# A change to a kernel

A Trainium2 kernel in raw Bass. Each change is traced through the code before it is run; then its result is given, and at the end why.

## The inputs

From the reference program:

~~~python
D_MODEL = 1024
BATCH = 1
SEQ = 128
DEPTH = 2
DEC_BATCH = 1
DEC_SEQ = 512
PAST_LEN = 128
GRID_W = 64
CHUNK = 128
D_MIX = D_MODEL
D_GMLP = D_MIX // 2
D_MLSTM = D_MIX - D_GMLP
H_GMLP = 4
H_MLSTM = 4
DH = D_MLSTM // H_MLSTM
CONV_K = 3
N_KEYS = 128
N_EXPERTS = N_KEYS * N_KEYS
PEER_HEADS = 8
PEER_TOPK = 16
D_KEY = 256
D_HALF = D_KEY // 2
N_GATES = 4 * H_MLSTM
D_IN = 2 * D_GMLP + 4 * D_MLSTM + N_GATES
SPLITS = [D_GMLP, 2 * D_GMLP, 2 * D_GMLP + 2 * D_MLSTM, 2 * D_GMLP + 3 * D_MLSTM, 2 * D_GMLP + 4 * D_MLSTM]
EPS = 1e-6
kernel_name = 'hybrid_gmlp_mlstm_peer_diffusion_step'
_drawn_inputs = setup_inputs
def setup_inputs(seed: int = 0) -> dict:
    key = jax.random.key(seed)
    ks = jax.random.split(key, 24)
    nrm = lambda k, shape, s: s * jax.random.normal(k, shape, jnp.float32)
    f_off = jnp.linspace(3.0, 6.0, H_MLSTM)
    z_off = jnp.zeros((H_MLSTM,), jnp.float32)
    gate_off = jnp.stack([z_off, f_off, z_off, f_off])
    return {
        'x_prompt': nrm(ks[0], (BATCH, SEQ, D_MODEL), 1.0),
        'x_sample': nrm(ks[1], (DEC_BATCH, DEC_SEQ, D_MODEL), 1.0),
        'state_C': nrm(ks[2], (DEC_BATCH, DEPTH, 2, H_MLSTM, DH, DH), DH ** -0.5),
        'state_n': nrm(ks[3], (DEC_BATCH, DEPTH, 2, H_MLSTM, DH), 1.0),
        'state_m': nrm(ks[4], (DEC_BATCH, DEPTH, 2, H_MLSTM), 0.5),
        'c': nrm(ks[5], (DEC_BATCH, D_MODEL), 1.0),
        'c_ctx': nrm(ks[6], (D_MODEL,), 1.0),
        'w_mod': nrm(ks[7], (DEPTH, D_MODEL, 6 * D_MODEL), 0.5 * D_MODEL ** -0.5),
        'b_mod': nrm(ks[8], (DEPTH, 6 * D_MODEL), 0.02),
        'w_in': nrm(ks[9], (DEPTH, D_MODEL, D_IN), D_MODEL ** -0.5),
        'b_gate': gate_off[None] + nrm(ks[10], (DEPTH, 4, H_MLSTM), 0.1),
        'conv_w': nrm(ks[11], (DEPTH, CONV_K, CONV_K, 2 * D_MLSTM), 0.3),
        'w_s': nrm(ks[12], (DEPTH, H_GMLP, CHUNK, CHUNK), CHUNK ** -0.5),
        'b_s': 1.0 + nrm(ks[13], (DEPTH, H_GMLP, CHUNK), 0.1),
        'mlstm_norm_w': 1.0 + nrm(ks[14], (DEPTH, D_MLSTM), 0.05),
        'w_out': nrm(ks[15], (DEPTH, D_MIX, D_MODEL), D_MIX ** -0.5),
        'peer_wq': nrm(ks[16], (DEPTH, D_MODEL, PEER_HEADS * D_KEY), D_MODEL ** -0.5),
        'peer_keys': nrm(ks[17], (DEPTH, PEER_HEADS, 2, N_KEYS, D_HALF), D_HALF ** -0.5),
        'peer_u': nrm(ks[18], (DEPTH, N_EXPERTS, D_MODEL), D_MODEL ** -0.5),
        'peer_v': nrm(ks[19], (DEPTH, N_EXPERTS, D_MODEL), 0.5),
        'final_norm_w': 1.0 + nrm(ks[20], (D_MODEL,), 0.05),
    }
def setup_inputs(seed=0):
    import zlib
    import numpy as np
    out = dict(_drawn_inputs(seed))
    spreads = {}
    factors = {'state_C': 4.438, 'state_n': 4.2, 'state_m': 6.365, 'mlstm_norm_w': 4.339}
    for name, (base, spread) in spreads.items():
        noise = np.random.default_rng([zlib.crc32(name.encode()), seed]).standard_normal(out[name].shape)
        drawn = base * np.exp(spread * noise) if base else spread * noise
        out[name] = __import__('jax').numpy.asarray(drawn.astype(out[name].dtype))
    for name, factor in factors.items():
        out[name] = (out[name] * factor).astype(out[name].dtype)
    return out
~~~

## The kernel

This version passes the check below. Parts that the changes do not touch are left out, as marked.

~~~python
from contextlib import ExitStack
import concourse.bass as bass
from concourse import mybir
F32 = mybir.dt.float32
U32 = mybir.dt.uint32
ALU = mybir.AluOpType
ACT = mybir.ActivationFunctionType
AX = mybir.AxisListType
P = 128
D = 1024
KD = D // P
SAMPLE_TILES = 4
TILES = SAMPLE_TILES + 1
CTX = TILES - 1
T = TILES * P
NS = SAMPLE_TILES * P
DEPTH = 2
GRID_W = 64
HEADS = 4
DH = 128
R = 2 * HEADS
ROWS = 64
D_G = 512
D_IN = 2 * D_G + 4 * D_G + 4 * HEADS
N_KEYS = 128
N_EXPERTS = N_KEYS * N_KEYS
PH = 8
TOPK = 16
EPS = 1e-6
LOWEST = -3.0e38
DENSE = 3
ND = DENSE * P
GATHERED = (3, 4)
XB, XA = 32, 16
X0 = XB + XA
NX = ND - X0
PARTS, SHARES = P // XB, P // XA
MOVED = 2 * P - X0
USLOTS, VSLOTS = 8, 8
OCT = 8
KEPT = P // 2
GW = NX - KEPT
FIRST_AT, NEXT_AT = 0, 24
SLOTS = 80
HIDDEN = TOPK - P // SHARES
BUNITS = P // PARTS // TOPK
ROUNDS = (0, 1, 1 + BUNITS, 1 + BUNITS + PH, 1 + BUNITS + 2 * PH)
# ... lines 48 to 54 stand in the diff
def up_to(n, share):
    return sum(share[m % 4] for m in range(n))
BY_VECTOR = [2 + OCT - BY_SCALAR[m] - BY_POOL[m] for m in range(4)]
def gathered_done(j):
    begun = HIDDEN + BY_STEP * max(0, min(j, STEADY) - 1)
    steps = range(STEADY, N_KEYS - 1)
    load = lambda s: 2 if s - NEXT_AT in HEAVY else 5
    return begun + (2 * UNITS * TOPK - HIDDEN - BY_STEP * (STEADY - 1)) * sum(load(s) for s in steps if s < j) // sum(load(s) for s in steps)
def rows_before(u, k):
    return u * TOPK + k - HIDDEN
def gathered_op(q):
    p, r = (q + TOPK) // (2 * TOPK), (q + TOPK) % (2 * TOPK)
    if p == 0:
        return "dot", 0, r - TOPK
    if p == UNITS:
        return "add", UNITS - 1, r
    if r == 0 or (r % 2 and r < 2 * TOPK - 1):
        return "dot", p, (r + 1) // 2
    return "add", p - 1, (r - 1) // 2
VA = DH + 1
class Lane:
    def __init__(self, eng, own):
        self.eng, self.own, self.sent, self.settled = eng, own, {}, {}
    def do(self, ins, sem=None):
        sem = self.own if sem is None else sem
        ins.then_inc(sem, 1)
        self.sent[sem.name] = (sem, self.sent.get(sem.name, (sem, 0))[1] + 1)
        return ins
    def settle(self):
        for name, (sem, n) in self.sent.items():
            if self.settled.get(name) != n:
                self.eng.wait_ge(sem, n)
                self.settled[name] = n
def build(nc, io):
    ctx = ExitStack()
# ... lines 90 to 97 left out
    with ctx:
# ... lines 99 to 158 left out
        w_u, w_o = carve(big, 21504, KD, D_G), carve(big, 25600, KD, D_G)
# ... lines 160 to 201 left out
        hot1 = carve(big, 21504, HOTS, OCT, P)
        hot2 = carve(big, 21504 + HOTS * OCT * P, HOTS, OCT, P)
# ... lines 204 to 251 left out
        for l in range(DEPTH):
# ... lines 253 to 262 left out
            s_w = [sem(f"w_{n}") for n in ("qk", "v", "vs", "u", "o", "out_a", "out_b", "q0", "q1")]
# ... lines 264 to 288 left out
            s_pe = sem("projections_copied")
# ... lines 290 to 339 left out
            NPROJ = 4 * TILES
# ... lines 341 to 346 left out
            def mix_sync(sp):
# ... lines 348 to 354 left out
                if first:
                    mod_weights(0)
                    sp.dma_start(x_res[:, 0:SAMPLE_TILES, :], io["x_sample"].rearrange("a (t p) d -> p (a t) d", p=P)).then_inc(s_in, 16)
# ... lines 358 to 361 left out
                sp.dma_start(w_qk, win[:, :, 2 * D_G:4 * D_G]).then_inc(s_w[0], 16)
# ... lines 363 to 371 left out
                sp.dma_start(w_v, win[:, :, 4 * D_G:5 * D_G]).then_inc(s_w[1], 16)
                sp.dma_start(w_vs, win[:, :, D_G:2 * D_G]).then_inc(s_w[2], 16)
# ... lines 374 to 377 left out
                sp.dma_start(w_u, win[:, :, 0:D_G]).then_inc(s_w[3], 16)
                sp.dma_start(w_o, win[:, :, 5 * D_G:6 * D_G]).then_inc(s_w[4], 16)
# ... lines 380 to 390 left out
                sp.dma_start(w_out[:, 0:KD // 2, :], io["w_out"][L].rearrange("a (k p) n -> p (a k) n", p=P)[:, 0:KD // 2, :]).then_inc(s_w[5], 16)
                sp.wait_ge(s_mix, HEADS)
                sp.dma_start(both(c_st[3])[:, :, 1, 0:DH], states[:, HEADS:R, :]).then_inc(s_cl, 16)
                sp.wait_ge(s_pp, NPROJ)
                sp.dma_start(w_out[:, KD // 2:KD, :], io["w_out"][L].rearrange("a (k p) n -> p (a k) n", p=P)[:, KD // 2:KD, :]).then_inc(s_w[6], 16)
# ... lines 396 to 403 left out
                sp.dma_start(wq[0], wpq[:, :, 0:D]).then_inc(s_w[7], 16)
                sp.wait_ge(s_yt, 2 * TILES)
                sp.dma_start(wq[1], wpq[:, :, D:2 * D]).then_inc(s_w[8], 16)
# ... lines 407 to 414 left out
            def mix_tensor(pe):
# ... lines 416 to 475 left out
                pe.wait_ge(s_w[0], 16)
# ... lines 477 to 492 left out
                def project(i, w):
                    t = i % TILES
                    if i == 0:
                        pe.wait_ge(s_conv, KD - 1 if first else 5)
                    if i >= 2:
                        pe.wait_ge(s_pe, i - 1)
                    if t == 0:
                        pe.wait_ge(s_w[1 + i // TILES], 16)
                    for k in range(KD):
                        last = pe.matmul(ps[:, i % 2, :], h_t[:, k, t * P:(t + 1) * P], w[:, k, :], start=(k == 0), stop=(k == KD - 1))
                    last.then_inc(s_pp, 1)
                for t in range(TILES):
                    project(t, w_v)
# ... lines 506 to 533 left out
                                         qk_t[:, h, c * P:(c + 1) * P], start=True, stop=True)
                    last.then_inc(s_sc, 1)
                for t in range(TILES):
                    project(TILES + t, w_vs)
                    if t < HEADS:
                        intra(t)
                def natural_k(c):
                    if c >= 2:
                        pe.wait_ge(s_ke, c - 1)
                    for h in range(HEADS):
                        last = pe.transpose(ps[:, 4 + c % 2, h * DH:(h + 1) * DH], qk_t[:, HEADS + h, c * P:(c + 1) * P], ident[:, :])
                    last.then_inc(s_kt, 1)
                for t in range(TILES):
                    project(2 * TILES + t, w_u)
                    for c in {0: (0, 1), 1: (2, 3), 2: (4,)}.get(t, ()):
                        natural_k(c)
                pe.wait_ge(s_vh, 1)
                pe.wait_ge(s_load, 16 * 5)
                pe.wait_ge(s_p, R)
                for h in range(HEADS):
                    if h >= 2:
                        pe.wait_ge(s_ya, 2 * (h - 1))
                    for a, b in ((0, SAMPLE_TILES), (SAMPLE_TILES, TILES)):
                        last = pe.matmul(pair(1 + 2 * (h % 2))[:, a * P:b * P], wst[:, h, :],
                                         vs[:, a:b, h * DH:(h + 1) * DH], start=True, stop=True)
                    last.then_inc(s_mix, 1)
                def chunk_sum(n):
                    c = UO[n]
                    pe.wait_ge(s_wv, n + 1)
                    if n == 0:
                        pe.wait_ge(s_ke, TILES)
                        pe.wait_ge(s_ya, 2 * HEADS)
                    else:
                        pe.wait_ge(s_ue, U_DONE[n - 1])
                    a, b = {0: (0, VA), SAMPLE_TILES - 1: (VA, 2 * VA)}.get(c, (0, 2 * VA))
# ... lines 569 to 577 stand in the diff
                        pe.wait_ge(s_ue, U_DONE[4])
                        pe.wait_ge(s_cs, 1)
                    else:
                        pe.wait_ge(s_ua, n)
                    for i in range(2):
                        h = 2 * x + i
                        q = qk_t[:, h, t * P:(t + 1) * P]
                        if t != CTX:
                            pe.matmul(ps[:, 4 + i, 0:2 * VA], q, c_st[t][:, h, :], start=True, stop=True)
                        for d in range(2):
                            last = pe.matmul(ps[:, 6 + i, d * VA:(d + 1) * VA], p_w[:, d * HEADS + h, t * P:(t + 1) * P], v_a[:, t, h, :],
                                             start=True, stop=True)
                    last.then_inc(s_op, 1)
                def mixed(t, part, src):
                    if t >= 1:
                        pe.wait_ge(s_ye, 2 * t)
                    if part == 0 and t >= 2:
                        pe.wait_ge(s_ha, 4 * (t - 1))
                    if part == 1:
                        pe.wait_ge(s_yb, t + 1)
                        if t >= 2:
                            pe.wait_ge(s_hb, 4 * (t - 1))
                    for h in range(HEADS):
                        last = pe.transpose(ps[:, 2 + part, h * P:(h + 1) * P], src[:, t, h * P:(h + 1) * P], ident[:, :])
                    last.then_inc(s_yt, 1)
# ... lines 603 to 615 stand in the diff
                for t in range(TILES):
                    mlstm(t, 0)
# ... lines 618 to 623 stand in the diff
                        out(t - 1, 1)
                    mixed(t, 0, ua)
                    mixed(t, 1, og)
                for half in range(2):
                    out(CTX, half)
                norm2_transposes(pe, TILES - 2, 2)
            def norm2_scale(act, t, bank, ks, done):
                cnd = 1 if t == CTX else 0
                for k in ks:
                    act.activation(h_t[:, k, t * P:(t + 1) * P], ps[:, bank + k // 4, (k % 4) * P:(k % 4 + 1) * P], ACT.Identity,
                                   bias=mod[:, 24 + k, cnd:cnd + 1], scale=mod[:, 32 + k, cnd:cnd + 1]).then_inc(done, 1)
            def mix_scalar(act):
                def mod_rows(j):
                    act.wait_ge(s_wm_used, 2 * (j + 1))
                    if j >= 2:
                        act.wait_ge(s_mcol, j - 1)
                    for q in range(4):
                        act.activation(mrow[32 * q:32 * q + 2, j % 2, :], ps[32 * q:32 * q + 2, 6, 0:NQ], ACT.Copy).then_inc(s_mrow, 1)
                def gate_row(n):
                    act.wait_ge(s_gt, n + 1)
                    act.activation(grow[0:8, n, :], ps[0:8, 7, 256:512], ACT.Copy).then_inc(s_gr, 1)
                    act.wait_ge(s_gr, n + 1)
                    act.dma_start(gate_rows[n].rearrange("(c s p) -> s c p", c=2, p=P),
                                  grow[0:8, n, :].rearrange("s (c p) -> s c p", c=2)).then_inc(s_grow, 16)
                if first:
                    act.dma_start(cond_t[:, :, :], io["cond_t"]).then_inc(s_cin, 16)
                    act.dma_start(bmod_t[:, :, :], io["bmod_t"]).then_inc(s_cin, 16)
                    act.wait_ge(s_cin, 32)
                    act.activation(cond_t[:, :, :], cond_t[:, :, :], ACT.Silu).then_inc(s_mrow, 1)
                    act.wait_ge(s_const, 1)
                    mod_rows(0)
                for t in range(TILES + 1 if first else 0):
                    if t < TILES:
                        act.wait_ge(s_ms, t + 1)
                        act.activation(stat[:, 0, t:t + 1], stat[:, 0, t:t + 1], ACT.Sqrt).then_inc(s_sq, 1)
# ... lines 659 to 674 left out
                def project(i):
                    phase, t = i // TILES, i % TILES
                    act.wait_ge(s_pp, i + 1)
                    src = ps[:, i % 2, :]
                    if phase == 0:
                        act.activation(v_a[:, t, :, 0:DH], src.rearrange("p (h d) -> p h d", d=DH), ACT.Copy).then_inc(s_pe, 1)
                    else:
                        act.activation((vs, ua, og)[phase - 1][:, t, :], src, ACT.Sigmoid if phase == 3 else ACT.Copy).then_inc(s_pe, 1)
                for n, j in enumerate(JO):
# ... lines 684 to 693 left out
                    if n == KD - 1:
                        project(0)
# ... lines 696 to 701 left out
                if first:
                    mod_rows(10)
                project(1)
                act.wait_ge(s_rowx, 1)
                act.activation(g_wp, g_wp, ACT.Exp, scale=-1.0).then_inc(s_rowe, 1)
                act.activation(g_em, g_em, ACT.Exp, scale=-1.0).then_inc(s_rowe, 1)
                act.activation(g_we, g_we, ACT.Exp).then_inc(s_rowe, 1)
                act.activation(small[:, 2, :], small[:, 2, :], ACT.Exp).then_inc(s_rowe, 1)
                project(2)
                if first:
                    mod_rows(NB - 1)
                for t in range(3, TILES):
                    project(t)
                if first:
                    gate_row(2 * DEPTH - 1)
                for t in range(TILES):
                    project(TILES + t)
                    for d in range(2 if t < HEADS else 0):
                        act.wait_ge(s_e2, 2 * t + d + 1)
                        v = p_w[:, d * HEADS + t, :]
                        act.activation(v, v, ACT.Exp).then_inc(s_e3, 1)
                def natural_k(c):
                    act.wait_ge(s_kt, c + 1)
                    act.activation(k_n[:, c, :], ps[:, 4 + c % 2, :], ACT.Copy).then_inc(s_ke, 1)
                project(2 * TILES)
                natural_k(0)
                natural_k(1)
                act.wait_ge(s_v2, 1)
                act.activation(ms2, ms2, ACT.Sqrt).then_inc(s_r2, 1)
                project(2 * TILES + 1)
                natural_k(2)
                natural_k(3)
                project(2 * TILES + 2)
                natural_k(4)
# ... lines 736 to 742 stand in the diff
                        continue
                    if c < SAMPLE_TILES - 1:
                        act.activation(c_st[c + 1][:, :, 0:VA], ps[:, 4:8, 0:VA], ACT.Copy).then_inc(s_ue, 1)
                    if c > 0:
                        act.activation(c_st[c - 1][:, :, VA:2 * VA], ps[:, 4:8, VA:2 * VA], ACT.Copy).then_inc(s_ue, 1)
                def prior(t, x):
                    act.wait_ge(s_op, 2 * t + x + 1)
                    if 2 * t + x >= 2:
                        act.wait_ge(s_hd, 2 * t + x - 1)
                    for i in range(2):
                        for d in range(2):
                            r = d * HEADS + 2 * x + i
                            act.activation(hn[x][:, i, d * VA:(d + 1) * VA], ps[:, 4 + i, d * VA:(d + 1) * VA], ACT.Identity,
                                           scale=cols[:, 1, t, r:r + 1]).then_inc(s_wp, 1)
                def mixed(t, part):
                    act.wait_ge(s_yt, 2 * t + part + 1)
                    if t >= 2 and part == 0:
                        act.wait_ge(s_o5, 2 * (t - 1))
                    act.activation(yT[t % 2][:, 4 * part:4 * part + 4, :].rearrange("p k t -> p (k t)"), ps[:, 2 + part, :],
                                   ACT.Copy).then_inc(s_ye, 1)
                def norm2_rows(t):
                    act.wait_ge(s_m2, t + 1)
                    act.activation(ss2[:, t:t + 1], ss2[:, t:t + 1], ACT.Sqrt).then_inc(s_q2, 1)
                    act.wait_ge(s_v5, t + 1)
                    act.activation(xn[t % 2], x_res[:, t, :], ACT.Identity, scale=rs2n[:, t:t + 1]).then_inc(s_x2, 1)
                if first:
                    act.wait_ge(s_mod, NB)
                for t in range(TILES):
                    if t != CTX:
                        prior(t, 0)
                        prior(t, 1)
                    if t >= 2:
                        act.wait_ge(s_n2, t - 1)
                        norm2_scale(act, t - 2, 2, range(4), s_ha)
                    act.wait_ge(s_m5, t + 1)
# ... lines 778 to 783 stand in the diff
                norm2_scale(act, TILES - 2, 2, range(4), s_ha)
                norm2_rows(CTX)
            def mix_pool(pool):
                if first:
                    lane = Lane(pool, s_const)
                    lane.do(pool.memset(mrow[:, :, :], 0.0))
                    lane.do(pool.memset(ident[:, :], 0.0))
                    lane.do(pool.memset(cap[:, :, :], 0.0))
                    lane.do(pool.memset(ones_row[:, :], 1.0))
                    lane.do(pool.memset(exp_base[:, :], -float(N_EXPERTS)))
                    lane.do(pool.memset(m_out[:, :], 0.0))
                    lane.do(pool.iota(iota16[:, :], pattern=[[1, TOPK]], base=0, channel_multiplier=0,
                                      allow_small_or_imprecise_dtypes=True))
                    lane.do(pool.iota(iota_k[:, :], pattern=[[1, N_KEYS]], base=0, channel_multiplier=0,
                                      allow_small_or_imprecise_dtypes=True))
                    lane.settle()
                    lane.do(pool.affine_select(out=ident[:, :], in_=ident[:, :], compare_op=ALU.not_equal, fill=1.0,
                                               base=0, pattern=[[-1, P]], channel_multiplier=1))
                    lane.do(pool.affine_select(out=cap[:, 0, :], in_=cap[:, 0, :], compare_op=ALU.is_ge, fill=LOWEST,
                                               base=0, pattern=[[1, P]], channel_multiplier=-1))
                    lane.do(pool.affine_select(out=cap[:, 1, :], in_=cap[:, 1, :], compare_op=ALU.is_ge, fill=LOWEST,
                                               base=0, pattern=[[-1, P]], channel_multiplier=1))
                    lane.settle()
                pool.wait_ge(s_qk, KD)
                pool.memset(v_a[:, :, :, DH:VA], 1.0).then_inc(s_kn, 1)
                for h in range(HEADS):
                    pool.wait_ge(s_silu, 2 * h + 2)
                    pool.tensor_scalar(qk_t[:, HEADS + h, :], qk_t[:, HEADS + h, :], float(DH) ** -0.5, None, ALU.mult).then_inc(s_kn, 1)
                for n in range(R):
                    h, d = n // 2, n % 2
                    pool.wait_ge(s_e1, n + 1)
                    v = p_w[:, d * HEADS + h, :].rearrange("p (c t) -> p c t", t=P)
                    pool.tensor_tensor(v, v, cap[:, d:d + 1, :].broadcast_to([P, TILES, P]), ALU.add).then_inc(s_e2, 1)
                pool.wait_ge(s_pe, TILES)
                pool.wait_ge(s_cc, 1)
# ... lines 819 to 828 left out
                for t in range(TILES):
                    pool.wait_ge(s_pe, 3 * TILES + t + 1)
                    pool.tensor_tensor(og[:, t, :], og[:, t, :], normw, ALU.mult).then_inc(s_ow, 1)
            def mix_vector(dve):
# ... lines 833 to 925 left out
                lane.do(dve.tensor_copy(small[32:32 + HEADS, 0, SAMPLE_TILES - 1:SAMPLE_TILES], m0[32:32 + HEADS, :]))
                lane.settle()
                for i in range(TILES):
                    for d in range(2):
                        c = i if d == 0 or i == CTX else SAMPLE_TILES - 1 - i
# ... lines 931 to 934 left out
                    for d in range(2):
                        c = i if d == 0 or i == CTX else SAMPLE_TILES - 1 - i
# ... lines 937 to 940 left out
                        if i < SAMPLE_TILES - 1:
                            cc = i + 1 if d == 0 else SAMPLE_TILES - 2 - i
# ... lines 943 to 984 left out
                dve.wait_ge(s_pe, 2 * TILES)
# ... lines 986 to 994 left out
                dve.wait_ge(s_pe, 3 * TILES)
                for h in range(HEADS):
                    dve.wait_ge(s_mix, h + 1)
                    for a, b in ((0, SAMPLE_TILES), (SAMPLE_TILES, TILES)):
# ... lines 999 to 1126 left out
            s_oh = sem("vector_one_hots")
            s_am = sem("scaled_one_hots")
            s_oh2 = sem("pool_one_hots")
# ... lines 1130 to 1149 left out
            SKIPPED = X0 // OCT
            GROUPS = DENSE * (P // OCT) - SKIPPED
# ... lines 1152 to 1159 left out
            with nc.Block() as block:
# ... lines 1161 to 1232 left out
                def _(pe):
                    mix_tensor(pe)
                    def natural_rows(n):
                        pe.wait_ge(s_ha, 4 * SAMPLE_TILES + KD)
                        pe.wait_ge(s_hb, 4 * SAMPLE_TILES)
# ... lines 1238 to 1247 left out
                    for g in range(2 * PH + 1):
                        if g < 2 * PH:
                            if g % PH == 0:
                                pe.wait_ge(s_w[7 + g // PH], 16)
# ... lines 1252 to 1257 left out
                        if g >= 1:
                            f = g - 1
                            if f == 0:
                                pe.wait_ge(s_key, 16)
                                pe.wait_ge(s_ha, 4 * SAMPLE_TILES)
                                pe.wait_ge(s_hb, 4 * SAMPLE_TILES)
# ... lines 1264 to 1268 left out
                                                 keys_t[:, f, :], start=True, stop=True)
                            last.then_inc(s_s, 1)
                        if g == 2:
                            norm2_transposes(pe, CTX, 6)
                        if g in (4, 6, 8):
                            natural_rows(g // 2 - 2)
                    def choices(i):
                        if i == 0:
                            pe.wait_ge(s_top, PH)
                            pe.wait_ge(s_rk, 1)
                        else:
                            pe.wait_ge(s_sbe, 2 * PH)
                        for q, src in enumerate((exp_i1, exp_i2, exp_gate)):
                            last = pe.transpose(ps[:, CHOICE_BANK[i], q * P:(q + 1) * P], src[:, i, :], ident[:, :])
                        last.then_inc(s_ft, 1)
                    pe.wait_ge(s_nat, NG + 1)
                    for g in range(2 * PH + 1):
                        if g == CHOICE_AT:
                            choices(0)
                        if g < 2 * PH:
                            pe.wait_ge(s_qe, 2 * PH + g - 1)
                            for k in range(KD):
                                last = pe.matmul(ps[:, g % 2, 0:NG * P], wq[g // PH][:, k, (g % PH) * P:(g % PH + 1) * P], h_t[:, k, ND:T],
                                                 start=(k == 0), stop=(k == KD - 1))
                            last.then_inc(s_q, 1)
                        if g >= 1:
                            f = g - 1
                            pe.wait_ge(s_qe, 2 * PH + f + 1)
                            if f >= 2:
                                pe.wait_ge(s_sbe, f - 1)
                            for t in range(NG):
                                last = pe.matmul(ps[:, 6 + f % 2, t * P:(t + 1) * P], q_g[:, f % 2, t * P:(t + 1) * P],
                                                 keys_t[:, f, :], start=True, stop=True)
                            last.then_inc(s_s, 1)
                    for n in range(GROUPS):
# ... lines 1304 to 1315 stand in the diff
                    def scores(par, u_count, free):
                        pe.wait_ge(s_us[par], u_count)
                        pe.wait_ge(s_ge, free)
                        for k in range(KD):
                            last = pe.matmul(ps[:, 6 + par, 0:NX], u_s[par][:, k, :], h_t[:, k, X0:ND], start=(k == 0), stop=(k == KD - 1))
                        last.then_inc(s_a, 1)
                    def products(par, v_count, ready, first=False, last_step=False):
                        pe.wait_ge(s_vs[par], v_count)
                        pe.wait_ge(s_h, ready)
                        for n in range(2):
                            last = pe.matmul(ps[:, 4 + n, :], h_s[par][:, MOVED:NX], v_s[par][:, n * 512:(n + 1) * 512],
                                             start=first, stop=False, skip_group_check=True)
                        if last_step:
                            last.then_inc(s_fin, 1)
                        for n in range(KD):
                            last = pe.matmul(ps[:, n // 2, n % 2 * MOVED:(n % 2 + 1) * MOVED], v_s[par][:, n * P:(n + 1) * P],
                                             h_s[par][:, 0:MOVED], start=first and n % 2 == 0, stop=False, skip_group_check=True)
                        if last_step:
                            last.then_inc(s_fin, 1)
                        else:
                            last.then_inc(s_g2, 1)
                    pe.wait_ge(s_fe, GROUPS)
                    scores(0, 16, 1)
                    scores(1, 16, 2)
                    products(0, 16, 1, first=True)
                    with pe.Fori(0, N_KEYS // 2 - 1) as m:
                        scores(0, 16 * (m + 2), 4 * m + 2)
                        products(1, 16 * (m + 1), 2 * m + 2)
                        scores(1, 16 * (m + 2), 4 * m + 4)
                        products(0, 16 * (m + 2), 2 * m + 3)
                    products(1, 16 * (N_KEYS // 2), N_KEYS, last_step=True)
                    pe.wait_ge(s_qr, 16 * (XA + PARTS + 4))
                    for n in range(2):
                        pe.matmul(ps[:, 6 + n, :], fold[:, :], u_ring[:, 7, n * 512:(n + 1) * 512], start=True, stop=False, skip_group_check=True)
                    for n in range(2):
# ... lines 1351 to 1355 left out
                    for n in range(KD):
                        last = pe.matmul(pair(3)[:, n * P:(n + 1) * P], y_turned[:, n, 0:P], ident[:, :], start=False, stop=True, skip_group_check=True)
                    last.then_inc(s_fin, 1)
                @block.scalar
                def _(act):
                    mix_scalar(act)
                    for g in range(2 * PH):
                        act.wait_ge(s_q, g + 1)
                        if g >= 2:
                            act.wait_ge(s_s, g - 1)
                        act.activation(q_r[:, g % 2, :], ps[:, g % 2, 0:ND], ACT.Copy).then_inc(s_qe, 1)
                        if g == 2:
                            act.wait_ge(s_n2, TILES)
                            norm2_scale(act, CTX, 6, range(KD), s_ha)
                        if g in (4, 6):
                            act.wait_ge(s_back, g // 2 - 1)
                            act.activation(y_nat[:, GATHERED[g // 2 - 2], :], pair(3), ACT.Copy).then_inc(s_nat, 1)
                        if g == 8:
                            act.wait_ge(s_back, NG + 1)
                            act.activation(y_nat[0:X0, 0, :], pair(3)[0:X0, :], ACT.Copy).then_inc(s_nat, 1)
                    def choices(i):
                        act.wait_ge(s_ft, i + 1)
                        act.activation(choice_t[:, i % 2, :], ps[:, CHOICE_BANK[i], 0:3 * P], ACT.Copy).then_inc(s_ce, 1)
                    def scale_hots(n):
                        i, g = (n + SKIPPED) // 16, (n + SKIPPED) % 16
                        act.wait_ge(s_oh, up_to(n, BY_VECTOR) + 1)
                        for tt in range(BY_SCALAR[n % 4]):
                            t = 2 * P + OCT * g + tt
                            act.activation(hot1[:, n % HOTS, tt, :], hot1[:, n % HOTS, tt, :], ACT.Identity,
                                           scale=choice_t[:, i % 2, t:t + 1]).then_inc(s_am, 1)
                    def evacuate(n):
                        i, g = (n + SKIPPED) // 16, (n + SKIPPED) % 16
                        if i:
                            act.wait_ge(s_gst[g // 8], 16 * i)
                        act.wait_ge(s_f, n + 1)
# ... lines 1391 to 1396 stand in the diff
                            act.activation(q_g[:, g % 2, :], ps[:, g % 2, 0:NG * P], ACT.Copy).then_inc(s_qe, 1)
                        if g >= 1:
                            act.wait_ge(s_s, 2 * PH + g)
                            act.activation(sc_b[:, :, g - 1, :], ps[:, 6 + (g - 1) % 2, 0:NG * P].rearrange("p (t k) -> p t k", k=P), ACT.Copy).then_inc(s_sbe, 1)
# ... lines 1401 to 1417 stand in the diff
                        evacuate(n - 1)
                    evacuate(GROUPS - 1)
                    act.wait_ge(s_fe, GROUPS)
                    def kept(j, par):
                        if j >= 2:
                            act.wait_ge(s_h, j - 1)
                        act.activation(g_s[par][:, GW:NX], gate_s[1][:, j, :], ACT.Copy).then_inc(s_ge, 1)
                    def gelu(j, par):
                        act.wait_ge(s_a, j + 1)
                        if j >= 2:
                            act.wait_ge(s_h, j - 1)
                        act.activation(gelu_s[par], ps[:, 6 + par, 0:NX], ACT.Gelu_apprx_tanh).then_inc(s_ge, 1)
                    for j in range(N_KEYS):
                        kept(j, j % 2)
                        gelu(j, j % 2)
                        if j == FIRST_AT + 7:
                            act.wait_ge(s_tv, 2 * PH)
                            act.dma_start(sc_4, ctx_scores.rearrange("p (k n) -> p k n", k=KD)).then_inc(s_csl, 16)
                        if j == FIRST_AT + 11:
                            act.wait_ge(s_b7, 2)
                            act.activation(exp_gate[:, G0:G0 + 1, :], gate_x4, ACT.Exp).then_inc(s_e7, 1)
                        if j == NEXT_AT + 30:
                            act.wait_ge(s_b7, 3)
                            act.activation(exp_gate[:, CTX:TILES, :], gate_x4, ACT.Exp).then_inc(s_e7, 1)
                        for q in range(gathered_done(j), gathered_done(j + 1)):
                            kind, u, k = gathered_op(q)
                            if kind == "dot" and k == TOPK - 1:
                                act.wait_ge(s_dot, rows_before(u + 1, 0))
                                act.activation(act_c, act_c, ACT.Gelu_apprx_tanh).then_inc(s_act, 1)
                                if u == UNITS - 1:
                                    act.wait_ge(s_qr, 16 * (XA + PARTS + 2))
                                    for n in range(2):
                                        act.dma_start(u_ring[:, 6 + n, :], part_sums[n]).then_inc(s_qr, 16)
                            for n in range(2):
                                if (kind, u, k) == ("dot", ROUNDS[n + 1] + 1, 6):
# ... lines 1453 to 1478 left out
                def _(dve):
# ... lines 1480 to 1623 left out
                    for n in range(GROUPS):
# ... lines 1625 to 1627 left out
                        if n >= HOTS:
                            dve.wait_ge(s_f, n + 1 - HOTS)
                        some = BY_SCALAR[n % 4]
                        dve.tensor_tensor(hot1[:, n % HOTS, 0:some, :], iota_k[:, :].unsqueeze(1).broadcast_to([P, some, N_KEYS]),
                                          choice_t[:, i % 2, OCT * g:OCT * g + some].unsqueeze(2).broadcast_to([P, some, N_KEYS]),
                                          ALU.is_equal).then_inc(s_oh, 1)
                        dve.tensor_tensor(hot2[:, n % HOTS, :, :], iota_k[:, :].unsqueeze(1).broadcast_to([P, OCT, N_KEYS]),
                                          choice_t[:, i % 2, P + OCT * g:P + OCT * (g + 1)].unsqueeze(2).broadcast_to([P, OCT, N_KEYS]),
                                          ALU.is_equal).then_inc(s_oh, 1)
                        for tt in range(some, OCT - BY_POOL[n % 4]):
                            t = OCT * g + tt
                            dve.tensor_scalar(hot1[:, n % HOTS, tt, :], iota_k[:, :], choice_t[:, i % 2, t:t + 1],
                                              choice_t[:, i % 2, 2 * P + t:2 * P + t + 1], ALU.is_equal, ALU.mult).then_inc(s_oh, 1)
# ... lines 1641 to 1647 left out
                    dve.wait_ge(s_f, GROUPS)
# ... lines 1649 to 1795 left out
                def _(pool):
# ... lines 1797 to 1808 left out
                    for n in range(GROUPS):
# ... lines 1810 to 1812 left out
                        if n >= HOTS:
                            pool.wait_ge(s_f, n + 1 - HOTS)
                        for tt in range(OCT - BY_POOL[n % 4], OCT):
                            t = OCT * g + tt
                            pool.tensor_scalar(hot1[:, n % HOTS, tt, :], iota_k[:, :], choice_t[:, i % 2, t:t + 1],
                                               choice_t[:, i % 2, 2 * P + t:2 * P + t + 1], ALU.is_equal, ALU.mult).then_inc(s_oh2, 1)
# ... lines 1819 to 1846 left out
                    pool.wait_ge(s_f, GROUPS)
# ... lines 1848 to 1929 left out
~~~

## The check

Each version is built for the chip and then run in the instruction-level simulator with its race detector on. The run must end, and the outputs must be finite and agree with the reference within bounds. A version can fail by a data race, a semaphore race, a deadlock, NaN or inf, wrong values, a read of memory that it has not written, or a refusal by the build. The simulator fills memory that was never written with NaN and refuses most reads of bytes that still belong to an earlier tile.

## Change 1, to the kernel above

~~~diff
--- before.py
+++ after.py
@@ -48,7 +48,8 @@
 UNITS = ROUNDS[-1]
 STEADY, BY_STEP = 18, 4
 HOTS = 3
-CHOICE_AT, CHOICE_BANK = 13, (4, 6, 7)
+CHOICE_AT, CHOICE_BANK = 16, (4, 6, 7)
+PREBUILT = 2 * PH + 1 - CHOICE_AT
 BY_SCALAR = (4, 5, 4, 5)
 BY_POOL = (2, 2, 2, 1)
 HEAVY = (30, 32, 34, 36)
@@ -569,9 +570,10 @@
                     for h in range(HEADS):
                         last = pe.matmul(ps[:, 4 + h, a:b], k_n[:, c, h * DH:(h + 1) * DH], wv[n % 2][:, h, a:b], start=True, stop=True)
                     last.then_inc(s_u, 1)
-                for t in range(TILES):
+                for t in range(SAMPLE_TILES):
                     project(3 * TILES + t, w_o)
-                    chunk_sum(t)
+                    for n in {0: (0,), 1: (1, 2), 2: (3,), 3: (4,)}[t]:
+                        chunk_sum(n)
                 def mlstm(t, x):
                     n = 2 * t + x
                     if n == 0:
@@ -603,13 +605,14 @@
                 def out(t, half):
                     n = 2 * t + half
                     if n < 2:
-                        pe.wait_ge(s_pe, NPROJ)
+                        pe.wait_ge(s_pe, NPROJ - 1 + n)
                         pe.wait_ge(s_w[5], 16)
-                        pe.wait_ge(s_w[6], 16)
                     else:
                         pe.wait_ge(s_t5, n - 1)
                     pe.wait_ge(s_ye, 2 * t + 2)
                     for k in range(KD):
+                        if n == 0 and k == KD // 2:
+                            pe.wait_ge(s_w[6], 16)
                         last = pe.matmul(ps[:, half, :], yT[t % 2][:, k, :], w_out[:, k, half * 512:(half + 1) * 512],
                                          start=(k == 0), stop=(k == KD - 1))
                     last.then_inc(s_o5, 1)
@@ -618,6 +621,8 @@
                     if t >= 1:
                         out(t - 1, 0)
                     mlstm(t, 1)
+                    if t == 0:
+                        project(4 * TILES - 1, w_o)
                     if t >= 2:
                         norm2_transposes(pe, t - 2, 2)
                     if t >= 1:
@@ -736,7 +741,8 @@
                 project(2 * TILES + 3)
                 project(2 * TILES + 4)
                 for n, c in enumerate(UO):
-                    project(3 * TILES + n)
+                    if n != 2:
+                        project(3 * TILES + max(0, n - (n > 2)))
                     act.wait_ge(s_u, n + 1)
                     if c == CTX:
                         act.activation(c_ctx, ps[:, 4:8, 0:2 * VA], ACT.Copy).then_inc(s_ue, 1)
@@ -778,6 +784,8 @@
                     act.activation(ss5[:, 4 * t:4 * t + 4], ss5[:, 4 * t:4 * t + 4], ACT.Sqrt).then_inc(s_r5, 1)
                     mixed(t, 0)
                     mixed(t, 1)
+                    if t == 0:
+                        project(4 * TILES - 1)
                     if t >= 1:
                         norm2_rows(t - 1)
                 act.wait_ge(s_n2, TILES - 1)
@@ -1304,12 +1312,16 @@
                         i, g = (n + SKIPPED) // 16, (n + SKIPPED) % 16
                         if g == 8 and i + 1 < DENSE:
                             choices(i + 1)
-                        pe.wait_ge(s_oh, up_to(n + 1, BY_VECTOR))
-                        pe.wait_ge(s_am, up_to(n + 1, BY_SCALAR))
-                        pe.wait_ge(s_oh2, up_to(n + 1, BY_POOL))
+                        pe.wait_ge(s_oh, up_to(n, BY_VECTOR) + 2)
                         if n >= 2:
                             pe.wait_ge(s_fe, n - 1)
                         for tt in range(OCT):
+                            if tt < BY_SCALAR[n % 4]:
+                                pe.wait_ge(s_am, up_to(n, BY_SCALAR) + tt + 1)
+                            if tt == BY_SCALAR[n % 4]:
+                                pe.wait_ge(s_oh, up_to(n + 1, BY_VECTOR))
+                            if tt >= OCT - BY_POOL[n % 4]:
+                                pe.wait_ge(s_oh2, up_to(n + 1, BY_POOL) - OCT + tt + 1)
                             last = pe.matmul(pair(1 + n % 2)[:, tt * P:(tt + 1) * P], hot2[:, n % HOTS, tt, :], hot1[:, n % HOTS, tt, :],
                                              start=True, stop=True)
                         last.then_inc(s_f, 1)
@@ -1391,6 +1403,8 @@
                         act.activation(gate_s[g // 8][:, :, OCT * (g % 8):OCT * (g % 8 + 1)], pair(1 + n % 2).rearrange("p (t j) -> p j t", j=P),
                                        ACT.Copy).then_inc(s_fe, 1)
                     for g in range(2 * PH + 1):
+                        if g == CHOICE_AT:
+                            choices(0)
                         if g < 2 * PH:
                             act.wait_ge(s_q, 2 * PH + g + 1)
                             act.wait_ge(s_s, 2 * PH + g - 1)
@@ -1401,17 +1415,14 @@
                         if g == 5:
                             act.wait_ge(s_b7, 1)
                             act.activation(exp_gate[:, 0:DENSE, :], gate_xa, ACT.Exp).then_inc(s_e7, 1)
-                        if g == CHOICE_AT:
-                            choices(0)
-                        if g >= 2 * PH + 1 - HOTS:
-                            scale_hots(g - (2 * PH + 1 - HOTS))
-                    for n in range(HOTS, GROUPS):
+                        if g >= CHOICE_AT:
+                            scale_hots(g - CHOICE_AT)
+                    for n in range(PREBUILT - 1):
+                        evacuate(n)
+                    for n in range(PREBUILT, GROUPS):
                         i, g = (n + SKIPPED) // 16, (n + SKIPPED) % 16
                         if g == 10 and i + 1 < DENSE:
                             choices(i + 1)
-                        if n == HOTS:
-                            evacuate(0)
-                            evacuate(1)
                         scale_hots(n)
                         if n == HOTS + 3:
                             act.activation(sc_4, sc_b[:, 0, :, :].rearrange("p (k a) b -> p k (a b)", a=2), ACT.Copy).then_inc(s_sbe, 1)
~~~

### Trace

1. Hunks in order.
- Constants: `CHOICE_AT` 13 to 16; new `PREBUILT = 2 * PH + 1 - CHOICE_AT` = 1.
- Tensor, w_o: four `project` calls (15 to 18), with chunk sums grouped (0), (1,2), (3), (4). Banks 0/1 and 4 to 7; `s_pp`, `s_pe`, `s_u`, `s_ue`.
- Tensor `out`: waits `NPROJ - 1 + n`; the wait on `s_w[6]` moves to n == 0, k == 4.
- Tensor: `project(19, w_o)` after `mlstm(0, 1)`, bank 1.
- Scalar: projections 15 to 18 spread over the `UO` loop; `project(19)` after `mixed(0, 1)`. Writes `og[:, 4]`, increments `s_pe`.
- Tensor, dense gates: the waits on `s_oh`, `s_am`, `s_oh2` go inside the `tt` loop. `hot1`, `hot2`, `pair(1 + n % 2)`.
- Scalar: `choices(0)` at the head of g == 16; `scale_hots` from g == 16; evacuations one group behind from n = 1.

2. Scalar projection indices. `project(3 * TILES + max(0, n - (n > 2)))` with n != 2 gives n=0: 15, n=1: 16, n=3: 17, n=4: 18. Each of 15 to 18 occurs once, in order, then 19. Since `act.wait_ge(s_pp, i + 1)` counts tensor projections in the same order, bank `i % 2` and tile `i % TILES` match on both sides. Project 19 has phase 3, t = 4, so it writes `og[:, 4, :]`.

3. Can the interleaving of chunk sums hang? Tensor: P15, C0, P16, C1, C2, P17, C3, P18, C4. Scalar: P15, U0, P16, U1, U2, P17, U3, P18, U4. P16 waits `s_pe` 15, P17 waits 16, P18 waits 17; all earlier scalar items. C1 waits for U0's evacuation through `U_DONE[0]`, C2 for U1, C3 for U2. Scalar U2 waits `s_u` 3, raised by C2, which needs only U1. The two lists have the same order, so no cycle forms. `s_wv` is filled in omitted lines whose visible inputs (`s_pe`, TILES and `s_cc`, 1) are old.

4. Project 19 on the tensor engine. It waits `s_pe >= 18`, which is the evacuation of project 17, the last user of bank 1. It has t = 4, so no weight wait; the `s_w[4]` wait was met at project 15. `mlstm` writes banks 4 to 7 and `mixed` banks 2 and 3, so bank 1 has no other user then. The scalar engine raised `s_pe` to 19 before leaving the `UO` loop, so the wait closes.

5. Does delaying `s_pe` 20 block something that tile 0 needs? Scalar t=0: `prior(0,0)`, `prior(0,1)`, `s_m5` wait, Sqrt, `mixed(0,0)`, `mixed(0,1)`, then P19. Tensor t=0: `mlstm(0,0)`, `mlstm(0,1)`, P19, `mixed(0,0)`, `mixed(0,1)`. `mixed(0,1)` needs `s_yb` 1. Pool scales `og` tile by tile: `pool.wait_ge(s_pe, 3 * TILES + t + 1)`, so tile 0 needs 16, and `s_ow` reaches 4 without P19. The fifth `s_ow` needs P19. Vector's wait on `s_ow` for tile 0 is in omitted lines; a per-tile count, the shape in which Pool increments, closes it, and a wait for TILES would hang. The printed lines show no such wait.

6. `out`. n=0 writes bank 0 and waits `s_pe` 19: project 18 (bank 0) evacuated. n=1 writes bank 1 and waits 20: project 19 evacuated. `out(0,0)` comes in t=1 after `mlstm(1,0)`; scalar P19 ended its t=0 turn without needing anything of t=1, so 20 arrives. For n >= 2 the `s_t5` chain is as before.

7. Second half of `w_out`. SP loads it after `sp.wait_ge(s_pp, NPROJ)`, that is after P19's matmuls have read `w_o`. Tensor waits `s_w[6]` at n=0, k=4, which is the first read of rows KD//2 onward. The k < 4 reads are covered by `s_w[5]`. n=1 reads all rows later on the same engine, whose queue has passed the wait. P19 precedes `out(0,0)`, so SP is not waiting on a later instruction. Whatever SP does in the omitted lines after that load comes later than before; the visible ones are the `wq` loads, first used after `mix_tensor`.

8. Does anything overwrite P19's inputs, now read later? `norm2_scale` on `h_t` columns of tile 0 first runs at scalar t=2, and the CTX columns are rewritten in the first routing loop. `yT[0]` is written after `s_yt` 1, raised after P19 on tensor; the Trainium skill's matmul page says matmuls complete in program order. `hn[0]` is written by `prior(0,0)` with no order against P19; its placement is omitted, so an alias with `w_o` (25600 on in `big`) cannot be tested. No printed line shows one.

9. `choices(0)` at g=16. Tensor waits `s_top` PH and `s_rk` 1, transposes into bank 4, then does scores f=15 in bank 7. Scalar at g=16 waits `s_ft` 1 first, then `s_s` 32. The order is the same on both engines. Scalar's Exp at g=5 that feeds `exp_gate` still precedes. Bank 4 is then written by group 1 through `pair(2)`: group 1's wait `up_to(1) + 2` = 6 on `s_oh` needs Vector's group 1 instructions, built from `choice_t`, hence after the scalar copy out of bank 4. Closed even for the very first `tt`.

10. Counts in the split waits. `BY_VECTOR` = 10-4-2, 10-5-2, 10-4-2, 10-5-1 = 4, 3, 4, 4. Vector's first two increments per group are the whole `hot1[0:some]` and `hot2`; `up_to(n) + 2` covers both. Group 0: tt 0..3 wait `s_am` 1..4; tt=4 waits `s_oh` 4, covering tt 4 and 5; tt=6 waits `s_oh2` 2-8+7 = 1; tt=7 waits 2. Group 1: `s_am` 5..9; tt=5 `s_oh` 7; tt=6, 7 wait `s_oh2` 3, 4. Group 3: some 5, tt=5 waits the full `s_oh` 15 for tt 5 and 6, and only tt=7 waits `s_oh2` 7. By the end of each group all three counts reach the old totals.

11. Could a Pool count of 1 stand for the wrong slice? Pool issues tt=6 then tt=7. The Trainium skill's GPSIMD page warns that cores run ahead, but says completion requires all eight cores and gates whatever waits on the semaphore. Each instruction raises its own increment at completion, and each core takes instructions in order, so tt=6 completes on all cores no later than tt=7. Count 1 is tt=6. ScalarE and VectorE queues are strict FIFO per the skill's PSUM page, which serves `s_am` and `s_oh`.

12. Slot reuse and progress. Scalar now: scale 0 at g=16, then scale 1, evacuate 0, scale 2, evacuate 1, scale 3, evacuate 2. Scale 3 waits `s_oh` up_to(3)+1 = 12; Vector's group 3 waits `s_f` 1, that is tensor group 0, whose inputs are ready. Tensor group 2 waits `s_fe` 1, from evacuate 0. At n=20, scale needs `s_f` 18 (group 17), which needs `s_fe` 16; scalar has evacuated through 18, giving 19. With X0=48, SKIPPED=6 and GROUPS=42, the last is scale 41, evacuate 40, then `evacuate(GROUPS - 1)`: 42 in all, each once.

13. Later choices. Tensor choices 1 before group 2 (g=8) waits `s_sbe` 16, done in the g loop; scalar takes it at n=4, after evacuate 2. Tensor does not need it earlier. Choices 2: tensor n=18, scalar n=20, writing `choice_t` slot 0, whose readers are groups up to 9; scalar has seen `s_f` 19, after every Vector, Pool and scalar write for those. `range(PREBUILT - 1)` is empty, and n=6 for `sc_4` still falls in the loop, with evacuations through 4 as before.

14. Evacuations 0 and 1 now come before scale 3 and not after scale 2 alone. Evacuate 0 writes `gate_s[0]` after `s_f` 1, which implies all routing matmuls and Vector's and Pool's group 0 work. Any alias read by Vector in groups 1 or 2 would be in omitted lines; none is printed.

15. Weighing. The printed counts, banks and orders agree. The riskiest new access is P19 into bank 1 with its late `og[:, 4]`, closed by `s_pe >= 18` before the write and `NPROJ - 1 + n` before `out` reuses the bank. What remains is unseen: Vector's `s_ow` wait and the placement of `hn`. The forecast is a pass.

Verdict before the run: it passes the check (chance of passing: 82 in 100).

### Result

The version passed the check.

## Why change 1 passed

A near version deadlocked:

~~~text
DeadlockException: Deadlock detected!
simulate(): machine quiescent with 33 timeline(s) still parked — deadlock:
  core 0 I-172: parked on SemWait { wait: SyncWait { sync_type: semaphore, id: 212, ant_name: Some("key_scores"), wait_mode: sem_ge_imm, wait_value: Some(32), wait_reg: None }, receive_overhead_ns: 0 }
  core 0 I-2062: parked on SemWait { wait: SyncWait { sync_type: semaphore, id: 211, ant_name: Some("queries_copied"), wait_mode: sem_ge_imm, wait_value: Some(32), wait_reg: None }, receive_overhead_ns: 12 }
[cut]
~~~

From that version to this one (the hunks that bear on the fault; one other is left out):

~~~diff
--- before.py
+++ after.py
@@ -50,4 +50,5 @@
 HOTS = 3
 CHOICE_AT, CHOICE_BANK = 16, (4, 6, 7)
+PREBUILT = 2 * PH + 1 - CHOICE_AT
 BY_SCALAR = (4, 5, 4, 5)
 BY_POOL = (2, 2, 2, 1)
@@ -1399,4 +1404,6 @@
                                        ACT.Copy).then_inc(s_fe, 1)
                     for g in range(2 * PH + 1):
+                        if g == CHOICE_AT:
+                            choices(0)
                         if g < 2 * PH:
                             act.wait_ge(s_q, 2 * PH + g + 1)
@@ -1409,15 +1416,12 @@
                             act.wait_ge(s_b7, 1)
                             act.activation(exp_gate[:, 0:DENSE, :], gate_xa, ACT.Exp).then_inc(s_e7, 1)
-                        if g == CHOICE_AT:
-                            choices(0)
-                        if g >= 2 * PH + 1 - HOTS:
-                            scale_hots(g - (2 * PH + 1 - HOTS))
-                    for n in range(HOTS, GROUPS):
+                        if g >= CHOICE_AT:
+                            scale_hots(g - CHOICE_AT)
+                    for n in range(PREBUILT - 1):
+                        evacuate(n)
+                    for n in range(PREBUILT, GROUPS):
                         i, g = (n + SKIPPED) // 16, (n + SKIPPED) % 16
                         if g == 10 and i + 1 < DENSE:
                             choices(i + 1)
-                        if n == HOTS:
-                            evacuate(0)
-                            evacuate(1)
                         scale_hots(n)
                         if n == HOTS + 3:
~~~

The place where it could most easily have broken is Scalar's order between `choices(0)` and the first `scale_hots`. `scale_hots(0)` waits `s_oh` >= 1. Vector raises that count only from `choice_t`, which Scalar's own `choices(0)` fills. Here `if g >= CHOICE_AT: scale_hots(g - CHOICE_AT)` puts group 0 at g = 16, after the copy at the head of that trip.

The near version already had `CHOICE_AT` = 16 but kept `if g >= 2 * PH + 1 - HOTS`, so group 0 was scaled at g = 14. Scalar would stop there with `s_qe` at 16 + 15 = 31. Tensor finishes g = 15 (`s_s` 31), and at g = 16 it waits `pe.wait_ge(s_qe, 2 * PH + f + 1)` = 32. That is the message's `queries_copied` 32 (I-2062, likely Tensor). The 32nd score never comes, so another instruction parks on `key_scores` 32 (I-172; its engine is not named). Scalar's own park is likely in the cut part. The rule comes from the code: an in-order engine must not wait for work that needs its own later instruction. The kernel before the change was safe because `choices(0)` at 13 preceded 14.

The split waits hold as well: each `tt` is covered by a wait issued at or before it (the one at `tt == BY_SCALAR[n % 4]` covers all of Vector's slices), and all three counts reach the old totals.

On a chip. No chip run of this version is shown, and a pass in the simulator leaves that open.

The trace in hindsight. The forecast was right. Steps 9 and 12 carry it: copy first at g = 16, then "scale 0 at g=16". Neither states that scaling before `choices(0)` would hang, so the main risk is closed only by the order written down. Step 14 is false: "Evacuations 0 and 1 now come before scale 3" presents as new what the old `if n == HOTS` block already did; what moved is evacuate 0, now ahead of scale 2. The other counts recount correctly (6, 12, 15, 7, 18, 19, 42). Steps 3, 5, 8 and 14 rested on left-out lines. The result settles, for the simulator, the doubts about Vector's `s_ow` wait, the placement of `hn` and aliases of `gate_s`.

To carry over. When a constant moves the step at which an engine produces a table, check that every wait on that same engine for work derived from the table is still issued after it, including loops whose start is computed from a different constant.
